# A change to a kernel

A Trainium2 kernel in raw Bass. Each change is traced through the code before it is run; then its result is given, and at the end why.

## The inputs

From the reference program:

~~~python
D_MODEL = 1024
BATCH = 1
SEQ = 512
DEPTH = 2
N_MIXERS = 2
N_CONV_LAYERS = (DEPTH + 1) // 2
N_ATTN_LAYERS = DEPTH // 2
CONV_WIDTH = 3
N_HEADS = 16
HEAD_DIM = D_MODEL // N_HEADS
GRID_W = 64
WIN_H_MAX = 8
WIN_W = 16
D_FF = 4 * D_MODEL
NORM_EPS = 1e-6
kernel_name = "hybrid_shortconv_natten2d_encoder"
_drawn_inputs = setup_inputs
def setup_inputs(seed: int = 0) -> dict:
    key = jax.random.key(seed)
    ks = jax.random.split(key, 16)
    d = D_MODEL
    f32 = jnp.float32
    nrm = lambda k, shp, s: jax.random.normal(k, shp, f32) * s
    return {
        "x": nrm(ks[0], (BATCH, SEQ, d), 1.0),
        "norm_mix": 1.0 + nrm(ks[1], (DEPTH, d), 0.05),
        "conv_w_in": nrm(ks[2], (N_CONV_LAYERS, d, 3 * d), d ** -0.5),
        "conv_w": nrm(ks[3], (N_CONV_LAYERS, CONV_WIDTH, d), CONV_WIDTH ** -0.5),
        "conv_w_out": nrm(ks[4], (N_CONV_LAYERS, d, d), d ** -0.5),
        "attn_w_qkv": nrm(ks[5], (N_ATTN_LAYERS, d, 3 * d), d ** -0.5),
        "attn_rpb": nrm(ks[6], (N_ATTN_LAYERS, N_HEADS, 2 * WIN_H_MAX - 1, 2 * WIN_W - 1), 0.5),
        "attn_w_o": nrm(ks[7], (N_ATTN_LAYERS, d, d), d ** -0.5),
        "norm_mlp": 1.0 + nrm(ks[8], (DEPTH, d), 0.05),
        "mlp_w_up": nrm(ks[9], (DEPTH, d, D_FF), d ** -0.5),
        "mlp_w_down": nrm(ks[10], (DEPTH, D_FF, d), D_FF ** -0.5),
        "norm_final": 1.0 + nrm(ks[11], (d,), 0.05),
    }
def setup_inputs(seed=0):
    import zlib
    import numpy as np
    out = dict(_drawn_inputs(seed))
    spreads = {}
    factors = {}
    for name, (base, spread) in spreads.items():
        noise = np.random.default_rng([zlib.crc32(name.encode()), seed]).standard_normal(out[name].shape)
        drawn = base * np.exp(spread * noise) if base else spread * noise
        out[name] = __import__('jax').numpy.asarray(drawn.astype(out[name].dtype))
    for name, factor in factors.items():
        out[name] = (out[name] * factor).astype(out[name].dtype)
    return out
~~~

## The kernel

This version passes the check below. Parts that the changes do not touch are left out, as marked.

~~~python
import concourse.bass as bass
from concourse import mybir
from contextlib import ExitStack
P = 128
D = 1024
SEQ = 512
KT = D // P
HEADS = 16
HD = D // HEADS
ROWS, GW, WIN = 8, 64, 16
CHUNKS = 4
EPS = 1e-6
# ... lines 13 to 15 left out
W_OUT = 24
W_MLP0 = 38
# ... lines 18 to 24 stand in the diff
NORMAL = ("P1", "P2", "P6", "P5", "P7", "P3", "P4")
# ... lines 26 to 31 stand in the diff
BY_UNIT = (0, 1, CHUNKS + 1)
FIRST_BANK = {"P1": 0, "P6": 0, "P7": 0, "P4": 0, "P5": 2, "P3": 2, "P2": 4}
UP_BANK = {"P1": 6, "P6": 6, "P7": 6, "P4": 6, "P5": 2, "P3": 2, "P2": 0}
# ... lines 35 to 47 left out
MATRIX = [(W_OUT, LAST, False)]
# ... lines 49 to 54 left out
SEQ_ATTN = 8
Y_ROLES = ("Y11", "Y12", "Y21", "Y22")
LOAD_ORDER = ("Y12", "Y11", "Y22", "Y21")
# ... lines 58 to 78 left out
KEYS = [(0, 24), (8, 31), (24, 31), (40, 24)]
HALVES = [(0, 1), (3, 2)]
# ... lines 81 to 86 left out
def up_unit(n, m):
    return mlp_first(n, 0) + m
# ... lines 89 to 100 stand in the diff
def by_block(tc):
    return [t for t in range(N_SECOND) if t not in BY_UNIT].index(tc)
# ... lines 103 to 111 stand in the diff
    n = sum(2 for p in done if p != "P2" or tc in ENDS) + (2 if tc in ENDS and "P7" in done else 0)
    return adds_before(tc) + n
def first_bank(tc, name):
    return 2 if name == "P4" and tc in ENDS else FIRST_BANK[name]
def x_index(tc, pos):
# ... lines 117 to 123 stand in the diff
    with ctx:
        def sb(name, shape, dt=f32):
            return ctx.enter_context(nc.sbuf_tensor(name, shape, dt))
        def sem(name):
            return ctx.enter_context(nc.semaphore(name))
# ... lines 129 to 135 stand in the diff
        wl_all = sb("w_l", [P, SLOTS, D], f32r)
        hx = sb("hx", [P, 8 * D], f32r)
        big = sb("big", [P, 18 * D])
# ... lines 139 to 152 left out
        def second_form(t, w):
            return t[:, w % SLOTS, :].rearrange("p (k n) -> p k n", k=2)
        hraw = big[:, 0:4096].rearrange("p (k t) -> p k t", k=KT)
        S1 = big[:, 4096:5120].rearrange("p (k t) -> p k t", k=4)
        S2 = big[:, 5120:6144].rearrange("p (k t) -> p k t", k=4)
# ... lines 158 to 160 left out
        def block4(ap):
            return ap.rearrange("p (k t) -> p k t", k=4)
# ... lines 163 to 185 left out
        V_AT = [(v_tile[0], v_tile[1]), (v_shift[0], v_shift[1]), (v_shift[1], v_shift[2]),
                (v_shift[2], v_shift[3])]
        q_h, q_l, k_h, k_l = (sx[:, 4096 + 512 * i:4608 + 512 * i] for i in range(4))
        prob = [big[:, 15360 + PROB_W * n:15360 + PROB_W * (n + 1)] for n in range(2)]
        probT = [big[:, 4096 + D * n:4096 + D * (n + 1)] for n in range(2)]
        head_bias = [big[:, 2 * BIAS_W * n:2 * BIAS_W * (n + 1)].rearrange("p (h k) -> p h k", h=2) for n in range(2)]
# ... lines 192 to 197 stand in the diff
            else:
                slot = 3 if order_of(tc)[pos] == "P4" else pos % 3
            at = 2 * D * slot + (D if low else 0)
            return hx[:, at:at + D].rearrange("p (k t) -> p k t", k=4)
        banks = ctx.enter_context(nc.psum_tensor("bank", [P, 4096], f32))
        bank = [banks[:, 512 * b:512 * b + 512] for b in range(8)]
# ... lines 204 to 215 stand in the diff
        def k_bank(j):
            return 1 if j else 6
        def up_bank(n, m):
            return norm_banks(2 * n + 1, 0)[m] if m < 4 else 6 + m % 2
        def score_at(half, n):
            first, width = (0 if n == 0 else ROWS * KEYS[HALVES[half][0]][1]), ROWS * KEYS[HALVES[half][n]][1]
            return slice(first, first + width)
        def prob_at(half, par_, n):
            at = score_at(half, n)
            offset = par_ * PROB_W // 2
# ... lines 226 to 231 stand in the diff
        xs_in = sem("xs_in")
        par_in = sem("par_in")
        gb_in = sem("gb_in")
        y_first = {role: sem(f"{role}_first") for role in Y_ROLES}
        y_in = {role: sem(f"{role}_in") for role in Y_ROLES}
# ... lines 237 to 254 left out
        w_split = sem("w_split")
        unit_done = sem("unit_done")
        tile_done = sem("tile_done")
        taken = sem("taken")
        chain = sem("chain")
# ... lines 260 to 275 left out
        adds = sem("adds")
# ... lines 277 to 299 left out
        s_done = sem("s_done")
        s_free = sem("s_free")
# ... lines 302 to 305 left out
        t_done = sem("t_done")
        pt_ready = sem("pt_ready")
# ... lines 308 to 315 stand in the diff
            return par[:, (5 + n) * KT + m:(5 + n) * KT + m + 1]
        def loaded(q, role):
            return (y_in[role], 16 * q) if q else (y_first[role], 16)
        def source(w):
# ... lines 320 to 325 left out
            role, there, count = {"P1": ("Y11", *loaded(q, "Y11")), "P2": ("Y21", *loaded(q, "Y21")),
# ... lines 327 to 336 left out
        def block_count(tc, name):
            order = order_of(tc)
# ... lines 339 to 344 left out
        def _(sp):
            sp.dma_start(par[:], small).then_inc(par_in, 16)
            for k in range(KT):
# ... lines 348 to 367 stand in the diff
                        sp.wait_ge(x_lo, 19 * by_unit(1 if q == 2 else CHUNKS + 1) + 16)
                    else:
                        sp.wait_ge(w_split, part_end(q - 2, "P4"))
                    if was == "T2" and q != SEQ_ATTN:
                        sp.wait_ge(t3_in, 16 * q)
                        sp.wait_ge(t4_in, 16 * q)
                    sp.dma_start(room[ROOMS[q][role]], blocks[q, Y_ROLES.index(role)]).then_inc(y_in[role], 16)
            load_ring(4, W_OUT + 4)
            load_matrix(1)
            load_ring(W_OUT + 4, W_OUT + 8)
# ... lines 378 to 386 stand in the diff
            sp.dma_start(out[1], xn[1]).then_inc(stored, 16)
            sp.wait_ge(out_ready, 1)
            sp.dma_start(out[0], xn[0]).then_inc(stored, 16)
            sp.wait_ge(out_act, 2)
            sp.dma_start(out[2][:, 512:D], xn[2][:, 512:D]).then_inc(stored, 16)
            for t in (2, 3):
                sp.wait_ge(out_ready, t)
                sp.dma_start(out[t][:, 0:512], xn[t][:, 0:512]).then_inc(stored, 16)
            sp.wait_ge(stored, 16 * 5)
        @block.gpsimd
        def _(pool):
            def add_sums(q):
                at = ROOMS[q]
                pool.wait_ge(t_sum, 2 * q + 2)
                pool.wait_ge(w_split, part_end(q, "P1"))
                pool.dma_start(room[at["Y11"]], room[at["T2"]], accum_op=ALU.add).then_inc(t3_in, 16)
                pool.wait_ge(w_split, part_end(q, "P2"))
                pool.dma_start(room[at["Y21"]], room[at["T2"]], accum_op=ALU.add).then_inc(t4_in, 16)
# ... lines 405 to 423 left out
            for role in LOAD_ORDER:
                pool.dma_start(room[ROOMS[0][role]], blocks[0, Y_ROLES.index(role)]).then_inc(y_first[role], 16)
            pool.dma_start(gb[:], gains).then_inc(gb_in, 16)
            pool.wait_ge(rows_in, 16 * ROWS)
            pool.wait_ge(masked_out, 16 * KT)
            for c in range(WIN):
                for blk in (0, 1, 3):
                    col = WIN * blk + c
                    start = min(max(col - WIN // 2, 0), GW - WIN)
                    at, first = start - KEYS[blk][0], start - col + WIN - 1
# ... lines 434 to 440 stand in the diff
            for half in range(2):
                pool.wait_ge(v_got, 4 * (half + 1))
                f = slice(512 * half, 512 * half + 512)
# ... lines 444 to 465 left out
        def _(pe):
            def three(dst, sh, sl, mh, ml, start, stop, again=False):
                nc.tensor.matmul(dst, sh, mh, start=start, stop=False, skip_group_check=again)
                nc.tensor.matmul(dst, sh, ml, start=False, stop=False, skip_group_check=again)
                return nc.tensor.matmul(dst, sl, mh, start=False, stop=stop, skip_group_check=again)
            def unit(w, b, half=None, ready=None, ks=range(KT)):
                wh, wl = first_form(wh_all, w), first_form(wl_all, w)
# ... lines 473 to 481 left out
            def transposes(n, half):
                for t in range(2):
                    pe.wait_ge(xn_odd if t else xn_even, 2 * (n - 1) + half + 1)
                    for k in range(KT):
                        b = norm_banks(n, half)[k // 2]
                        at = 256 * (k % 2) + P * t
                        last = nc.tensor.transpose(bank[b][:, at:at + P], xn[2 * half + t][:, P * k:P * k + P], ident[:])
                        if t and k % 2:
                            last.then_inc(tr_done, 1)
# ... lines 491 to 597 left out
            def values_unit(w, tiles, banks, ready):
                wh, wl = second_form(wh_all, w), second_form(wl_all, w)
# ... lines 600 to 609 left out
            def scores(half, j):
# ... lines 611 to 613 left out
                for n, b in enumerate(HALVES[half]):
                    c0, nk = KEYS[b]
                    keys = slice(ROWS * c0, ROWS * (c0 + nk))
                    for q, k in ((q_h, k_h), (q_h, k_l), (q_l, k_h)):
                        for par_ in range(2):
                            rows = slice(HD * par_, HD * par_ + HD)
# ... lines 620 to 622 left out
            def prob_transposes(half, j):
                if j == 0:
                    pe.wait_ge(banks_zero, 2)
                pe.wait_ge(p_ready, 2 * j + (half + 1))
                pe.wait_ge(pt_ready, 2 * j + half)
                pe.wait_ge(pt_ready_o, 2 * j + half)
                for par_ in range(2):
                    for n, b in enumerate(HALVES[half]):
                        at = prob_at(half, par_, n).start
                        for c, (_, width) in enumerate(CHUNKS_OF[b]):
                            t = 2 * n + c
                            last = nc.tensor.transpose(tposed[par_][0:width, P * t:P * t + P],
                                                       prob[half][:, at + P * c:at + P * c + width], ident[:])
                last.then_inc(t_done, 1)
            def values(half, j):
# ... lines 638 to 644 stand in the diff
                    for c in range(2):
                        for par_ in range(2):
# ... lines 647 to 662 stand in the diff
            pe.wait_ge(piece_hi, 1)
            pe.wait_ge(a_hi, 1)
# ... lines 665 to 715 left out
            for j in range(KT - 1):
# ... lines 717 to 722 left out
                pe.wait_ge(s_free, 2 * j + 2)
                unit(W_QK + 2 * j + 3, k_bank(j + 1))
                prob_transposes(1, j)
# ... lines 726 to 772 stand in the diff
            def hi(w):
                if w >= W_END:
                    return
                src, there, count = source(w)
                act.wait_ge(there, count)
                act.wait_ge(unit_done, w - 3)
                nc.scalar.activation(wh_all[:, w % SLOTS, :], src, ACT.Copy).then_inc(w_hi, 1)
            def x_first(tc, m):
                act.wait_ge(h_ready, 8 * by_unit(tc) + m + 1)
                if tc and m in (0, 4):
                    act.wait_ge(unit_done, product_end(tc - 1, 3 + m // 4))
# ... lines 784 to 790 left out
            def x_rest(tc, pos):
                src = {"P7": hraw[:, 0:4, 256:512], "P3": hraw[:, 4:8, 0:256], "P4": hraw[:, 4:8, 256:512]}[order_of(tc)[pos]]
# ... lines 793 to 795 left out
            def squares(n, t, part):
                cols = slice(0, D) if part is None else slice(512 * part, 512 * part + 512)
                junk = xn[t][:, cols]
                nc.scalar.activation(junk, xs[:, t, cols], ACT.Square,
                                     accum_out=sqa[:, n - 1, part or 0, t:t + 1]).then_inc(sq_acc, 1)
# ... lines 801 to 816 left out
            def a_round(n, half):
                at = slice(256 * half, 256 * half + 256)
                for k in range(KT):
                    act.wait_ge(tr_done, 8 * (n - 1) + 4 * half + k // 2 + 1)
                    src = bank[norm_banks(n, half)[k // 2]][:, 256 * (k % 2):256 * (k % 2) + 256]
                    nc.scalar.activation(a_h[:, k, at], src, ACT.Copy, scale=gain(n, k)).then_inc(a_hi, 1)
            def x_block(tc, name):
                pos = pos_of(tc, name)
                if name in ("P5", "P6", "P7", "P3"):
                    act.wait_ge(sb_ready, 4 * by_block(tc) + {"P5": 1, "P7": 2, "P6": 3, "P3": 4}[name])
                else:
                    act.wait_ge(xb_ready, 4 * by_block(tc) + {"P4": 1, "P1": 2, "P2": 4}[name])
                if name != "P4" and pos >= 3:
                    act.wait_ge(unit_done, product_end(tc, pos - 3))
# ... lines 831 to 836 stand in the diff
                act.wait_ge(c_relu, 4 * tb + i + 1)
                nc.scalar.activation(dst, dst, ACT.Square).then_inc(xb_ready, 1)
            def up_seven(n, c):
                tb, tc = 3 * n + c - 1, 1 + CHUNKS * n + c
                first = MATRIX[7 * n + 2 * c][0]
                for pos in range(7):
# ... lines 843 to 846 left out
                    act.wait_ge(unit_done, first + 2 * pos + 2)
# ... lines 848 to 855 left out
                    elif pos == 3:
                        nc.scalar.activation(X_BLOCK["X11"], up_pair("P5"), ACT.Copy).then_inc(up_copy, 1)
# ... lines 858 to 864 left out
                        act.wait_ge(c_sum, 3 * tb + 3)
                        relu_square(tb, 2, X_BLOCK["X21"], X_BLOCK["X21"])
# ... lines 867 to 872 stand in the diff
                for pos in range(7 if n is None else 5):
                    for u in range(2):
# ... lines 875 to 880 stand in the diff
                        if pos < 2:
                            x_rest(tc, pos + 4)
                        if pos == pos_of(tc, "P6"):
# ... lines 884 to 889 left out
                act.wait_ge(adds, adds_after(tc, "P3"))
# ... lines 891 to 953 left out
            act.wait_ge(raw_in[0], 16)
            act.wait_ge(wave_done, 1)
            nc.scalar.activation(wh_all[:, 0, 0:512], raw_all[:, 0:512], ACT.Copy).then_inc(half_hi, 1)
            act.wait_ge(var_ready, 1)
            nc.scalar.activation(tok[:, 1, :], tok[:, 0, :], ACT.Sqrt).then_inc(std_ready, 1)
            act.wait_ge(unit_done, 1)
            nc.scalar.activation(wh_all[:, 0, 512:1024], raw_all[:, 512:1024], ACT.Copy).then_inc(w_hi, 1)
            for w in range(5, W_B + 4):
                hi(w)
            for m in range(KT):
                hi(W_B + m + 4)
# ... lines 965 to 970 stand in the diff
                hi(W_V + i + 4)
                if i in (0, 3, 7):
                    half = 0 if i < 7 else 1
                    for t in ((0, 1) if i == 0 else (2, 3) if i == 3 else range(4)):
                        if i == 0:
                            act.wait_ge(v_done, 1)
                        else:
                            act.wait_ge(unit_done, W_V + i + 1)
                        nc.scalar.activation(v_tile[t][:, 512 * half:512 * half + 512], bank[V_BANKS[half][t]][:],
                                             ACT.Copy).then_inc(v_got, 1)
            def round_q(j):
                act.wait_ge(unit_done, W_QK + 2 * j + 1)
                nc.scalar.activation(q_h, bank[q_bank(j)][:], ACT.Copy, scale=HD ** -0.5).then_inc(qk_hi, 1)
            def round_k(j):
                act.wait_ge(unit_done, W_QK + 2 * j + 2)
                nc.scalar.activation(k_h, bank[k_bank(j)][:], ACT.Copy).then_inc(qk_hi, 1)
# ... lines 987 to 990 left out
            for j in range(KT):
# ... lines 992 to 998 left out
                                                        accum_out=stat[:, half, 2, q:q + 1])
                    last.then_inc(exp_done, 1)
# ... lines 1001 to 1036 stand in the diff
        @block.vector
        def _(dve):
            steps = [0]
            def link(instruction):
                steps[0] = steps[0] + 1
                instruction.then_inc(chain, 1)
                dve.wait_ge(chain, steps[0])
            def lo(w):
                if w >= W_END:
                    return
                s = w % SLOTS
                src, _, _ = source(w)
                dve.wait_ge(w_hi, w + 1)
                nc.vector.tensor_tensor(wl_all[:, s, :], src, wh_all[:, s, :].bitcast(f32), ALU.subtract).then_inc(w_split, 1)
# ... lines 1051 to 1074 left out
            def x_rest(tc, pos):
                src = {"P7": hraw[:, 0:4, 256:512], "P3": hraw[:, 4:8, 0:256], "P4": hraw[:, 4:8, 256:512]}[order_of(tc)[pos]]
# ... lines 1077 to 1084 left out
                    nc.vector.tensor_tensor(room[at["Y12"]], room[at["Y12"]], room[at["Y11"]], ALU.subtract).then_inc(t_sum, 1)
# ... lines 1086 to 1090 left out
                    nc.vector.tensor_tensor(room[at["T2"]], room[at["Y12"]], room[at["Y22"]], ALU.subtract).then_inc(t_sum, 1)
# ... lines 1092 to 1101 left out
                    link(nc.vector.tensor_tensor(t0, t0, u_part("P1", False).bitcast(f32), ALU.subtract))
                elif i == 2:
                    nc.vector.tensor_tensor(t0, t0, u_part("P1", True).bitcast(f32), ALU.subtract).then_inc(in_sum, 1)
# ... lines 1105 to 1169 left out
            def add(index, t, f, b):
                if index > 1:
                    dve.wait_ge(adds, index - 1)
                cols = slice(512 * f, 512 * f + 512)
                nc.vector.tensor_tensor(xs[:, t, cols], bank[b][:], xs[:, t, cols], ALU.add).then_inc(adds, 1)
# ... lines 1175 to 1420 left out
            def soft_scores(half, j):
# ... lines 1422 to 1425 left out
                for par_ in range(2):
                    for n, b in enumerate(HALVES[half]):
                        q = 2 * par_ + n
                        last = nc.vector.tensor_tensor_reduce(
                            out=prob[half][:, prob_at(half, par_, n)], in0=score[half][par_][:, score_at(half, n)],
                            in1=head_bias[j % 2][:, par_, BIAS_AT[b]:BIAS_AT[b] + ROWS * KEYS[b][1]],
                            scale=1.0, scalar=-3e38, op0=ALU.add, op1=ALU.max,
# ... lines 1433 to 1437 left out
            def normalise(half, j):
                done = 2 * j + (half + 1)
                dve.wait_ge(exp_done, done)
                nc.vector.reciprocal(stat[:, half, 3, :], stat[:, half, 2, :]).then_inc(inv_ready, 1)
                dve.wait_ge(inv_ready, done)
                for par_ in range(2):
                    for n in range(2):
                        t = prob[half][:, prob_at(half, par_, n)]
                        q = 2 * par_ + n
                        last = nc.vector.tensor_scalar(t, t, stat[:, half, 3, q:q + 1], None, ALU.mult)
                last.then_inc(p_ready, 1)
            def evacuate(half, j):
                dve.wait_ge(t_done, 2 * j + (half + 1))
                nc.vector.tensor_copy(probT[half][:, 512:1024], tposed[1][:]).then_inc(pt_ready_o, 1)
            def take_q(j):
                dve.wait_ge(qk_hi, 2 * j + 1)
                nc.vector.scalar_tensor_tensor(out=q_l, in0=bank[q_bank(j)][:], scalar=HD ** -0.5, in1=q_h.bitcast(f32),
                                               op0=ALU.mult, op1=ALU.subtract).then_inc(taken, 1)
            def take_k(j):
                dve.wait_ge(qk_hi, 2 * j + 2)
                nc.vector.tensor_tensor(k_l, bank[k_bank(j)][:], k_h.bitcast(f32), ALU.subtract).then_inc(taken, 1)
            take_q(0)
# ... lines 1460 to 1502 stand in the diff
           mlp_w_up, mlp_w_down, norm_final):
    import numpy as np
# ... lines 1505 to 1509 left out
    def wide(w, rows, cols):
        block = w[2 * P * rows:2 * P * (rows + 1), 512 * cols:512 * (cols + 1)]
        return block.reshape(2, P, 512).transpose(1, 0, 2).reshape(P, 1024)
    def quarters(w):
        return [np.concatenate([wide(w, 2 * a, b), wide(w, 2 * a + 1, b)], axis=1) for a in range(2) for b in range(2)]
    w_in, w_qkv = conv_w_in[0], attn_w_qkv[0]
    order = []
    for m in range(KT):
        order += [units(w_in, 0, KT + m), units(w_in, 0, 2 * KT + m)]
    order += [units(w_in, 0, m) for m in range(KT)]
    order += [units(mlp_w_up[0], 0, m) for m in range(KT)]
    w_v = w_qkv[:, 2 * D:]
# ... lines 1522 to 1528 stand in the diff
    sevens = [conv_w_out[0]]
    for n in range(2):
# ... lines 1531 to 1535 left out
    blocks = np.stack([np.stack(quarters(w)) for w in sevens])
    x_tok = x[0].reshape(ROWS, GW, D).transpose(1, 0, 2).reshape(4, P, D)
    x_t = x[0].reshape(ROWS, GW, D).transpose(2, 1, 0).reshape(KT, P, SEQ)
# ... lines 1539 to 1545 stand in the diff
    args = [nc.dram_tensor(name, a.shape, mybir.dt.from_np(a.dtype), kind="ExternalInput").ap()
            for name, a in arrays.items()]
# ... lines 1548 to 1551 left out
~~~

## The check

Each version is built for the chip and then run in the instruction-level simulator with its race detector on. The run must end, and the outputs must be finite and agree with the reference within bounds. A version can fail by a data race, a semaphore race, a deadlock, NaN or inf, wrong values, a read of memory that it has not written, or a refusal by the build. The simulator fills memory that was never written with NaN and refuses most reads of bytes that still belong to an earlier tile.

## Change 1, to the kernel above

~~~diff
--- before.py
+++ after.py
@@ -18,7 +18,7 @@
 W_V = W_MLP0 + MLP_UNITS
 W_QK = W_V + 8
 W_WO = W_QK + 16
-W_MLP1 = W_WO + 8
+W_MLP1 = W_WO + 14
 W_END = W_MLP1 + MLP_UNITS
 SLOTS = 4
 X_SLOTS = 4
@@ -26,6 +26,9 @@
 LAST = ("P1", "P2", "P5", "P6", "P3", "P7", "P4")
 INNER = ("P1", "P5", "P6", "P2", "P7", "P3", "P4")
 INNER_LAST = ("P1", "P5", "P6", "P2", "P3", "P7", "P4")
+WO_ORDER = ("P1", "P7", "P4", "P6", "P5", "P2", "P3")
+WO_PART = {"P1": "Y11", "P7": "T3", "P4": "T4", "P6": "T2", "P5": "T1", "P2": "Y21", "P3": "Y22"}
+WO_BANK = {"P1": (0, 2), "P6": (0, 2), "P7": (3, 1), "P4": (3, 1), "P5": (7, 4), "P3": (7, 4), "P2": (5, 6)}
 N_SECOND = 1 + 2 * CHUNKS
 ENDS = (0, CHUNKS, 2 * CHUNKS)
 STARTS = (0, 1, CHUNKS + 1)
@@ -89,12 +92,14 @@
 def ring_of(w):
     if w < W_OUT:
         return w
-    for first, at in ((W_MLP0, W_OUT), (W_MLP1, W_OUT + 40)):
+    for first, at in ((W_MLP0, W_OUT), (W_MLP1, W_OUT + 46)):
         if first <= w < first + 8:
             return at + w - first
     if W_V <= w < W_MLP1:
         return W_OUT + 8 + w - W_V
     return None
+def wo_unit(name):
+    return W_WO + 2 * WO_ORDER.index(name)
 UNIT_OF_RING = [w for w in range(W_END) if ring_of(w) is not None]
 def by_unit(tc):
     return BY_UNIT.index(tc)
@@ -103,9 +108,9 @@
 def adds_before(tc):
     if tc == 0:
         return 0
-    return 16 + 12 * (tc - 1) if tc <= CHUNKS else 16 + 12 * CHUNKS + 4 + 8 + 12 * (tc - 1 - CHUNKS)
+    return 16 + 12 * (tc - 1) if tc <= CHUNKS else 16 + 12 * CHUNKS + 4 + 18 + 12 * (tc - 1 - CHUNKS)
 ADDS_WO = 16 + 12 * CHUNKS + 4
-SQ_PER = (6, 6, 4, 6)
+SQ_PER = (6, 6, 6, 6)
 def adds_after(tc, name):
     order = order_of(tc)
     done = order[:order.index(name) + 1]
@@ -117,7 +122,7 @@
     return X_SLOT_OF.get(order_of(tc)[pos], pos)
 def product_end(tc, pos):
     return second_first(tc) + 2 * pos + 2
-def encoder(nc, x, x_tok, wave, weights, blocks, small, gains, rpb, out):
+def encoder(nc, x, x_tok, wave, weights, blocks, wo, small, gains, rpb, out):
     f32, f32r = mybir.dt.float32, mybir.dt.float32r
     ALU, ACT = mybir.AluOpType, mybir.ActivationFunctionType
     ctx = ExitStack()
@@ -129,7 +134,7 @@
         xs = sb("xs", [P, 4, D])
         a_h = sb("a_h", [P, KT, SEQ], f32r)
         a_l = sb("a_l", [P, KT, SEQ], f32r)
-        with nc.sbuf_tensor("raw", [P, 4 * D], f32) as raw_all:
+        with nc.sbuf_tensor("raw", [P, 6 * D], f32) as raw_all:
             pass
         sx = sb("sx", [P, 6 * D], f32r)
         wh_all = sb("w_h", [P, SLOTS, D], f32r)
@@ -192,6 +197,18 @@
         BIAS_AT = [0, 8 * 24, 8 * 24, 8 * 55]
         h_h = hx[:, 0:4096].rearrange("p (k t) -> p k t", k=KT)
         h_l = hx[:, 4096:8192].rearrange("p (k t) -> p k t", k=KT)
+        h_raw = big[:, 8192:10240].rearrange("p (k t) -> p k t", k=4)
+        s_raw = {"S1": h_raw[:, :, 0:256], "S2": h_raw[:, :, 256:512], "S4": block4(big[:, 14336:15360])}
+        s3_room = s_raw["S4"]
+        negated = raw_all[:, 4 * D:6 * D]
+        def s_part(name, low):
+            k, t = {"S1": (0, 0), "S2": (4, 0), "S4": (0, 256)}[name]
+            return (a_l if low else a_h)[:, k:k + 4, t:t + 256]
+        def wo_part(name, low):
+            if name in ("P5", "P6", "P3"):
+                return s_part({"P5": "S1", "P6": "S2", "P3": "S4"}[name], low)
+            k, t = {"P1": (0, 256), "P7": (0, 0), "P4": (4, 0), "P2": (4, 256)}[name]
+            return (h_l if low else h_h)[:, k:k + 4, t:t + 256]
         def x_part(tc, pos, low):
             if tc in BY_UNIT:
                 slot = (7 * tc + x_index(tc, pos)) % X_SLOTS
@@ -204,12 +221,12 @@
         def up_pair(name):
             return block4(banks[:, 512 * UP_BANK[name]:512 * UP_BANK[name] + 1024])
         score, tposed, attn_out = [bank[2:4], [bank[1], bank[7]]], bank[4:6], bank[6]
+        attn_last = bank[7]
         sums, spread = bank[7][:, 0:4], bank[6]
         def norm_banks(n, half):
             if n == 3:
-                return [(0, 1, 2, 7), (3, 4, 5, 6)][half]
+                return [(0, 2, 3, 1), (4, 5, 6, 7)][half]
             return [(4, 5, 6, 7), (2, 3, 0, 1)][half]
-        WO_BANKS = [(0, 1, 7, 2), (3, 4, 5, 6)]
         V_BANKS = [(4, 5, 6, 7), (0, 1, 2, 3)]
         def q_bank(j):
             return 0 if j else 7
@@ -226,6 +243,7 @@
             return slice(offset + at.start, offset + at.stop)
         rows_dram = nc.dram_tensor("bias_rows", [HEADS, ROWS, 31, ROWS], f32, kind="Internal").ap()
         bias_dram = nc.dram_tensor("bias_tiles", [P, HEADS, BIAS_W], f32, kind="Internal").ap()
+        wo_sums = nc.dram_tensor("wo_sums", [4, P, 2 * D + 16], f32, kind="Internal").ap()[:, :, 0:2 * D]
         raw_in = [sem(f"raw_in{s}") for s in range(4)]
         first_in = [sem(f"first_in{k}") for k in range(KT)]
         x_in = [sem(f"x_in{m}") for m in range(KT)]
@@ -308,8 +326,21 @@
         pt_ready_o = sem("pt_ready_o")
         pv_done = sem("pv_done")
         hh_hi = sem("hh_hi")
+        raw_h = sem("raw_h")
+        hh_lo = sem("hh_lo")
+        attn_free = sem("attn_free")
+        s3_ready = sem("s3_ready")
+        s3_hi = sem("s3_hi")
+        s3_lo = sem("s3_lo")
+        s2_last = sem("s2_last")
+        s_hi = {name: sem(f"{name}_hi") for name in ("S1", "S2", "S4")}
+        s_lo = {name: sem(f"{name}_lo") for name in ("S1", "S2", "S4")}
+        wo_in = sem("wo_in")
+        wo_neg = sem("wo_neg")
+        wo_copy = sem("wo_copy")
+        wo_stored = sem("wo_stored")
+        wo_sum = sem("wo_sum")
         qk_hi = sem("qk_hi")
-        hh_ready = sem("hh_ready")
         def gain(n, m):
             return par[:, n * KT + m:n * KT + m + 1]
         def tap(n, m):
@@ -348,20 +379,30 @@
                 sp.dma_start(xT[:, k, :], x[k]).then_inc(x_in[k], 16)
                 if k:
                     sp.dma_start(raw_all[:, 4 * P * k:4 * P * (k + 1)], wave[k]).then_inc(first_in[k], 16)
+            def ring_source(r):
+                w = UNIT_OF_RING[r]
+                if not W_WO <= w < W_MLP1:
+                    return weights[r if w < W_WO else r - 14]
+                pos, u = divmod(w - W_WO, 2)
+                part, at = WO_PART[WO_ORDER[pos]], slice(D * u, D * u + D)
+                return wo[Y_ROLES.index(part)][:, at] if part in Y_ROLES else wo_sums[int(part[1]) - 1][:, at]
             def load_ring(first, last):
                 for r in range(first, last):
                     sp.wait_ge(w_split, UNIT_OF_RING[r - 4] + 1)
-                    sp.dma_start(raw_all[:, D * (r % 4):D * (r % 4 + 1)], weights[r]).then_inc(raw_in[r % 4], 16)
+                    if UNIT_OF_RING[r] == W_WO:
+                        sp.wait_ge(wo_sum, 16 * 4)
+                    sp.dma_start(raw_all[:, D * (r % 4):D * (r % 4 + 1)], ring_source(r)).then_inc(raw_in[r % 4], 16)
                     if r == 16:
                         sp.wait_ge(ssq_added, KT - 1)
                         for t in range(4):
                             sp.dma_start(xs[:, t, :], x_tok[t]).then_inc(xs_in, 16)
-            def load_matrix(q):
+            def load_matrix(q, roles=LOAD_ORDER):
                 before = {at: role for role, at in ROOMS[q - 1].items()}
-                for role in LOAD_ORDER:
+                for role in roles:
                     was = before[ROOMS[q][role]]
                     if q == SEQ_ATTN:
                         sp.wait_ge(pv_done, 2 * KT)
+                        sp.wait_ge(s_lo["S4"], 2)
                     elif was != "free":
                         sp.wait_ge(w_split, part_end(q - 1, LAST_USE[was]))
                     elif q in (2, SEQ_ATTN + 1):
@@ -378,9 +419,11 @@
             for q in range(2, SEQ_ATTN):
                 load_matrix(q)
             sp.wait_ge(unit_done, MATRIX[SEQ_ATTN - 1][0])
-            load_ring(W_OUT + 8, W_OUT + 40)
-            load_matrix(SEQ_ATTN)
-            load_ring(W_OUT + 40, W_OUT + 48)
+            ends = [ring_of(W_MLP1) + i for i in (-2, 0, 1, 3, 8)]
+            load_ring(W_OUT + 8, ends[0])
+            for i, role in enumerate(LOAD_ORDER):
+                load_matrix(SEQ_ATTN, (role,))
+                load_ring(ends[i], ends[i + 1])
             for q in range(SEQ_ATTN + 1, N_MATRIX):
                 load_matrix(q)
             sp.wait_ge(out_act, 1)
@@ -434,7 +477,23 @@
                     dst = bias_dram[8 * c:8 * c + 8, :, BIAS_AT[blk] + 8 * at:BIAS_AT[blk] + 8 * at + 128]
                     src = rows_dram[:, :, first:first + WIN, :].rearrange("h r c k -> r h (c k)")
                     pool.dma_start(dst, src).then_inc(tiles_in, 16)
-            for q in range(SEQ_ATTN):
+            pool.dma_start(negated, wo[0]).then_inc(wo_in, 16)
+            for t, role in ((0, "Y12"), (2, "Y11"), (3, "Y21")):
+                pool.dma_start(wo_sums[t], wo[Y_ROLES.index(role)]).then_inc(wo_copy, 16)
+            pool.wait_ge(wo_copy, 16 * 3)
+            pool.wait_ge(wo_neg, 1)
+            pool.dma_start(wo_sums[0], negated, accum_op=ALU.add).then_inc(wo_sum, 16)
+            pool.wait_ge(wo_sum, 16)
+            pool.dma_start(negated, wo[3]).then_inc(wo_in, 16)
+            add_sums(0)
+            pool.wait_ge(wo_neg, 2)
+            pool.dma_start(wo_sums[1], negated).then_inc(wo_stored, 16)
+            pool.wait_ge(wo_stored, 16)
+            pool.dma_start(wo_sums[1], wo_sums[0], accum_op=ALU.add).then_inc(wo_sum, 16)
+            pool.wait_ge(wo_sum, 16 * 2)
+            for t in (2, 3):
+                pool.dma_start(wo_sums[t], wo_sums[1], accum_op=ALU.add).then_inc(wo_sum, 16)
+            for q in range(1, SEQ_ATTN):
                 add_sums(q)
             pool.wait_ge(w_split, second_first(CHUNKS) + 14)
             pool.memset(v_shift[3][HD:P, :], 0.0).then_inc(shift_zero, 1)
@@ -638,7 +697,10 @@
                 pe.wait_ge(pt_ready, 2 * j + (half + 1))
                 pe.wait_ge(pt_ready_o, 2 * j + (half + 1))
                 if half == 0:
-                    pe.wait_ge(hh_ready, j)
+                    if j <= 4:
+                        pe.wait_ge(hh_hi, j)
+                    else:
+                        pe.wait_ge(attn_free, j - 4)
                     pe.wait_ge(shift_zero, 1)
                     pe.wait_ge(v_in, 16 * 7 * (1 if j < 4 else 2))
                 for n, b in enumerate(HALVES[half]):
@@ -647,16 +709,23 @@
                             rows = slice(HD * par_, HD * par_ + HD)
                             feats = slice(P * j + HD * par_, P * j + HD * par_ + HD)
                             at = 512 * par_ + P * (2 * n + c)
-                            last = nc.tensor.matmul(attn_out[rows, P * b:P * b + P], V_AT[b][c][:, feats],
+                            dst = attn_last if j == KT - 1 and half else attn_out
+                            last = nc.tensor.matmul(dst[rows, P * b:P * b + P], V_AT[b][c][:, feats],
                                                     probT[half][:, at:at + P], start=c == 0, stop=c == 1)
                 last.then_inc(pv_done, 1)
-            def o_step(i, j, t):
-                w, k, b = W_WO + i, 2 * i + j, WO_BANKS[0][t]
+            def o_step(name, k, t):
+                w = wo_unit(name) + k // 2
                 wh, wl = second_form(wh_all, w), second_form(wl_all, w)
+                xh, xl = wo_part(name, False), wo_part(name, True)
                 pe.wait_ge(w_split, w + 1)
-                pe.wait_ge(hh_ready, k + 1)
-                return three(bank[b][:], h_h[:, k, P * t:P * t + P], h_l[:, k, P * t:P * t + P], wh[:, j, :], wl[:, j, :],
-                             k == 0, k == KT - 1)
+                return three(bank[WO_BANK[name][t]][:], xh[:, k, P * t:P * t + P], xl[:, k, P * t:P * t + P],
+                             wh[:, k % 2, :], wl[:, k % 2, :], k == 0 and name in ("P1", "P7", "P5", "P2"), k == 3, True)
+            def o_blocks(name, ks):
+                for k in ks:
+                    for t in range(2):
+                        last = o_step(name, k, t)
+                    if k % 2:
+                        last.then_inc(unit_done, 1)
             pe.wait_ge(const_ready, 3)
             for _ in range(11):
                 nc.tensor.matmul(bank[5][:, 0:P], ones[:], ident[:], start=True, stop=True)
@@ -726,47 +795,45 @@
                 values(0, j)
                 values(1, j)
             j = KT - 1
-            early = [(i, a, t) for t in range(3) for i in range(3) for a in range(2)]
             scores(0, j)
             scores(1, j)
-            for step in early[:6]:
-                o_step(*step)
+            pe.wait_ge(hh_lo, 4)
+            o_step("P1", 0, 0)
+            o_step("P1", 1, 0)
+            pe.wait_ge(s_free, 2 * KT - 1)
+            o_step("P1", 0, 1)
+            o_step("P1", 1, 1).then_inc(unit_done, 1)
+            o_blocks("P1", (2, 3))
+            prob_transposes(0, j)
             pe.wait_ge(s_free, 2 * KT)
-            for step in early[6:8]:
-                o_step(*step)
-            prob_transposes(0, j)
-            for step in early[8:16]:
-                o_step(*step)
+            pe.wait_ge(s3_lo, 4)
+            o_blocks("P7", range(4))
             prob_transposes(1, j)
-            for step in early[16:]:
-                o_step(*step)
             values(0, j)
-            for t in range(3):
-                o_step(3, 0, t)
+            pe.wait_ge(adds, ADDS_WO + 4)
+            pe.wait_ge(hh_lo, 7)
+            o_blocks("P4", range(3))
             values(1, j)
-            for i in range(3):
-                o_step(i, 0, 3)
-                o_step(i, 1, 3).then_inc(unit_done, 1)
-            o_step(3, 0, 3)
-            for t in range(4):
-                last = o_step(3, 1, t)
-            last.then_inc(unit_done, 1)
-            for half in range(2):
-                for i in range(4):
-                    w = W_WO + 4 + i
-                    wh, wl = second_form(wh_all, w), second_form(wl_all, w)
-                    pe.wait_ge(w_split, w + 1)
-                    for a in range(2):
-                        k = 2 * i + a
-                        for t in (2 * half, 2 * half + 1):
-                            last = three(bank[WO_BANKS[1][t]][:], h_h[:, k, P * t:P * t + P],
-                                         h_l[:, k, P * t:P * t + P], wh[:, a, :], wl[:, a, :], k == 0, k == KT - 1)
-                    if half:
-                        last.then_inc(unit_done, 1)
-                    if half and i == 2:
-                        transposes(3, 0)
-                if half == 0:
-                    last.then_inc(tile_done, 1)
+            pe.wait_ge(hh_lo, 8)
+            o_blocks("P4", (3,))
+            pe.wait_ge(adds, ADDS_WO + 2)
+            pe.wait_ge(s_lo["S2"], 2)
+            o_blocks("P6", range(4))
+            pe.wait_ge(s_lo["S1"], 2)
+            pe.wait_ge(attn_free, 4)
+            o_blocks("P5", range(4))
+            pe.wait_ge(hh_lo, 9)
+            o_blocks("P2", range(4))
+            pe.wait_ge(adds, ADDS_WO + 12)
+            pe.wait_ge(s_lo["S4"], 2)
+            pe.wait_ge(w_split, W_MLP1)
+            for k in range(4):
+                last = o_step("P3", k, 0)
+            last.then_inc(tile_done, 1)
+            transposes(3, 0)
+            for k in range(4):
+                last = o_step("P3", k, 1)
+            last.then_inc(unit_done, 2)
             mlp(1)
         @block.scalar
         def _(act):
@@ -831,6 +898,7 @@
                 nc.scalar.activation(x_part(tc, pos, False), block_source(tc, pos), ACT.Copy).then_inc(xb_hi, 1)
             def in_round(n, i):
                 act.wait_ge(in_sum, 4 * n + i + 1)
+                act.wait_ge(wo_stored, 16)
                 nc.scalar.activation(u_part(IN_ORDER[i], False), sum_raw[(1, 0, 1, 0)[i]], ACT.Copy).then_inc(in_hi, 1)
             def relu_square(tb, i, src, dst):
                 nc.scalar.activation(dst, src, ACT.Relu).then_inc(c_relu, 1)
@@ -867,6 +935,9 @@
                     else:
                         relu_square(tb, 3, up_pair("P4"), X_BLOCK["X12"])
                         x_block(tc, "P6")
+            def negate(i):
+                act.wait_ge(wo_in, 16 * (i + 1))
+                nc.scalar.activation(negated, negated, ACT.Copy, scale=-1.0).then_inc(wo_neg, 1)
             def second(tc):
                 first, n = second_first(tc), {0: 1, CHUNKS: 2, 2 * CHUNKS: 4}.get(tc)
                 order = order_of(tc)
@@ -875,6 +946,8 @@
                         hi(first + 2 * pos + u + 4)
                         if (pos, u) == (0, 0) and tc in BY_UNIT:
                             x_sums(tc, 3)
+                    if tc == 0 and pos == 2:
+                        negate(1)
                     if tc in BY_UNIT:
                         if tc and pos == 4:
                             in_round((tc - 1) // CHUNKS, 2)
@@ -965,6 +1038,8 @@
                 x_first(0, m)
                 if m > 4:
                     x_sums(0, m - 5)
+                if m == 3:
+                    negate(0)
             second(0)
             mlp(0)
             for i in range(8):
@@ -1001,36 +1076,70 @@
                 def evacuate(half):
                     act.wait_ge(t_done, 2 * j + (half + 1))
                     nc.scalar.activation(probT[half][:, 0:512], tposed[0][:], ACT.Copy).then_inc(pt_ready, 1)
+                def s3_round(k):
+                    act.wait_ge(s3_ready, k + 1)
+                    nc.scalar.activation(h_h[:, k, 0:256], s3_room[:, k, :], ACT.Copy).then_inc(s3_hi, 1)
+                def s_round(name, ks):
+                    nc.scalar.activation(s_part(name, False)[:, ks, :], s_raw[name][:, ks, :], ACT.Copy).then_inc(s_hi[name], 1)
                 exps(0)
                 exps(1)
-                if j < KT - 1:
-                    act.wait_ge(s_done, 2 * j + 2)
-                    round_q(j + 1)
-                    hi(W_QK + 2 * j + 6)
+                if j == KT - 1:
+                    break
+                act.wait_ge(s_done, 2 * j + 2)
+                round_q(j + 1)
+                hi(W_QK + 2 * j + 6)
+                if 0 < j < 5:
+                    s3_round(j - 1)
                 evacuate(0)
-                if j < KT - 1:
-                    round_k(j + 1)
+                round_k(j + 1)
                 evacuate(1)
-                if j < KT - 1:
-                    hi(W_QK + 2 * j + 7)
+                hi(W_QK + 2 * j + 7)
                 act.wait_ge(pv_done, 2 * j + 2)
-                nc.scalar.activation(h_h[:, j, :], attn_out[:], ACT.Copy).then_inc(hh_hi, 1)
-            for i in range(4):
-                hi(W_WO + i + 4)
-            act.wait_ge(adds, ADDS_WO + 6)
+                if j < 4:
+                    nc.scalar.activation(h_raw[:, j, :], attn_out[:], ACT.Copy).then_inc(raw_h, 1)
+                    nc.scalar.activation(h_h[:, j, 256:512], attn_out[:, 256:512], ACT.Copy).then_inc(hh_hi, 1)
+                else:
+                    nc.scalar.activation(h_h[:, j, :], attn_out[:], ACT.Copy).then_inc(hh_hi, 1)
+            hi(W_WO + 4)
+            act.wait_ge(attn_free, 3)
+            act.wait_ge(unit_done, W_WO)
+            s_round("S2", slice(0, 3))
+            evacuate(0)
+            hi(W_WO + 5)
+            s_round("S1", slice(0, 3))
+            s_round("S4", slice(0, 3))
+            hi(W_WO + 6)
+            hi(W_WO + 7)
+            evacuate(1)
+            act.wait_ge(pv_done, 2 * KT - 1)
+            nc.scalar.activation(h_h[:, KT - 1, 0:256], attn_out[:, 0:256], ACT.Copy).then_inc(hh_hi, 1)
+            act.wait_ge(s2_last, 1)
+            s_round("S2", slice(3, 4))
+            s_round("S1", slice(3, 4))
+            hi(W_WO + 8)
+            act.wait_ge(pv_done, 2 * KT)
+            nc.scalar.activation(h_h[:, KT - 1, 256:512], attn_last[:, 256:512], ACT.Copy).then_inc(hh_hi, 1)
+            act.wait_ge(attn_free, 4)
+            s_round("S4", slice(3, 4))
+            for w in range(W_WO + 9, W_WO + 14):
+                hi(w)
+            act.wait_ge(adds, ADDS_WO + 12)
             squares(3, 0, None)
             squares(3, 1, None)
             root(3, 0)
+            hi(W_WO + 14)
             normalised(3, 0)
-            hi(W_WO + 8)
-            hi(W_WO + 9)
+            hi(W_WO + 15)
             a_round(3, 0)
-            hi(W_WO + 10)
-            hi(W_WO + 11)
-            act.wait_ge(adds, ADDS_WO + 8)
-            squares(3, 2, None)
-            squares(3, 3, None)
+            act.wait_ge(adds, ADDS_WO + 16)
+            squares(3, 2, 0)
+            squares(3, 3, 0)
+            hi(W_WO + 16)
+            for t in range(2):
+                act.wait_ge(adds, ADDS_WO + 17 + t)
+                squares(3, 2 + t, 1)
             root(3, 1)
+            hi(W_WO + 17)
             normalised(3, 2)
             a_round(3, 1)
             mlp(1)
@@ -1460,43 +1569,120 @@
             lo(W_QK + 3)
             take_k(0)
             lo(W_QK + 4)
-            for j in range(KT):
+            def h_rest(j, at, src=attn_out):
+                dve.wait_ge(hh_hi, j + 1 + at.start // 256)
+                nc.vector.tensor_tensor(h_l[:, j, at], src[:, at], h_h[:, j, at].bitcast(f32),
+                                        ALU.subtract).then_inc(hh_lo, 1)
+            def s1_sum(k):
+                link(nc.vector.tensor_tensor(s_raw["S1"][:, k, :], attn_out[:, 0:256], s_raw["S1"][:, k, :], ALU.add))
+            def s2_sum(k):
+                return nc.vector.tensor_tensor(s_raw["S2"][:, k, :], s_raw["S2"][:, k, :], s_raw["S1"][:, k, :], ALU.subtract)
+            def s4_sum(k):
+                dve.wait_ge(s3_lo, 4)
+                src = attn_last if k == 3 else attn_out
+                nc.vector.tensor_tensor(s_raw["S4"][:, k, :], src[:, 256:512], s_raw["S2"][:, k, :],
+                                        ALU.add).then_inc(attn_free, 1)
+            def s_rest(name, ks):
+                dve.wait_ge(s_hi[name], 1 if ks.start == 0 else 2)
+                nc.vector.tensor_tensor(s_part(name, True)[:, ks, :], s_raw[name][:, ks, :],
+                                        s_part(name, False)[:, ks, :].bitcast(f32), ALU.subtract).then_inc(s_lo[name], 1)
+            def s3_rest(k):
+                dve.wait_ge(s3_hi, k + 1)
+                nc.vector.tensor_tensor(h_l[:, k, 0:256], s3_room[:, k, :], h_h[:, k, 0:256].bitcast(f32),
+                                        ALU.subtract).then_inc(s3_lo, 1)
+            for j in range(KT - 1):
                 soft_scores(0, j)
                 soft_scores(1, j)
                 normalise(0, j)
-                lo(W_QK + 2 * j + 5) if j < KT - 1 else lo(W_WO + 3)
+                lo(W_QK + 2 * j + 5)
                 evacuate(0, j)
                 normalise(1, j)
-                if j < KT - 1:
-                    take_q(j + 1)
-                    lo(W_QK + 2 * j + 6)
+                take_q(j + 1)
+                lo(W_QK + 2 * j + 6)
+                if 0 < j < 5:
+                    s3_rest(j - 1)
                 evacuate(1, j)
-                if j < KT - 1:
-                    take_k(j + 1)
-                dve.wait_ge(hh_hi, j + 1)
-                nc.vector.tensor_tensor(h_l[:, j, :], attn_out[:], h_h[:, j, :].bitcast(f32), ALU.subtract).then_inc(hh_ready, 1)
-            for i in range(4):
-                lo(W_WO + i + 4)
+                take_k(j + 1)
+                if j < 4:
+                    dve.wait_ge(raw_h, j + 1)
+                    nc.vector.tensor_tensor(s3_room[:, j, :], h_raw[:, j, 0:256], h_raw[:, j, 256:512],
+                                            ALU.subtract).then_inc(s3_ready, 1)
+                    dve.wait_ge(hh_hi, j + 1)
+                    nc.vector.tensor_tensor(h_l[:, j, 256:512], h_raw[:, j, 256:512], h_h[:, j, 256:512].bitcast(f32),
+                                            ALU.subtract).then_inc(hh_lo, 1)
+                else:
+                    h_rest(j, slice(0, 512))
+                    s1_sum(j - 4)
+                    link(s2_sum(j - 4))
+                    s4_sum(j - 4)
+            j = KT - 1
+            soft_scores(0, j)
+            soft_scores(1, j)
+            normalise(0, j)
+            lo(W_WO + 3)
+            normalise(1, j)
+            evacuate(0, j)
+            dve.wait_ge(unit_done, W_WO + 2)
+            for t in range(2):
+                add(ADDS_WO + 1 + t, 2 + t, 0, WO_BANK["P1"][t])
+            lo(W_WO + 4)
+            s_rest("S2", slice(0, 3))
+            lo(W_WO + 5)
             dve.wait_ge(unit_done, W_WO + 4)
-            for t in range(4):
-                add(ADDS_WO + t, t, 0, WO_BANKS[0][t])
-            dve.wait_ge(tile_done, 3)
             for t in range(2):
-                add(ADDS_WO + 4 + t, t, 1, WO_BANKS[1][t])
+                add(ADDS_WO + 3 + t, t, 1, WO_BANK["P7"][t])
+            evacuate(1, j)
+            dve.wait_ge(hh_hi, KT)
+            s1_sum(3)
+            s2_sum(3).then_inc(s2_last, 1)
+            h_rest(j, slice(0, 256))
+            lo(W_WO + 6)
+            lo(W_WO + 7)
+            s_rest("S2", slice(3, 4))
+            s_rest("S1", slice(0, 3))
+            s_rest("S1", slice(3, 4))
+            h_rest(j, slice(256, 512), attn_last)
+            dve.wait_ge(s2_last, 1)
+            s4_sum(3)
+            s_rest("S4", slice(0, 3))
+            s_rest("S4", slice(3, 4))
+            lo(W_WO + 8)
+            dve.wait_ge(unit_done, W_WO + 6)
+            for t in range(2):
+                add(ADDS_WO + 5 + t, t, 0, WO_BANK["P4"][t])
+            lo(W_WO + 9)
+            dve.wait_ge(unit_done, W_WO + 8)
+            for t in range(2):
+                add(ADDS_WO + 7 + t, t, 1, WO_BANK["P6"][t])
+            for t in range(2):
+                add(ADDS_WO + 9 + t, t, 0, WO_BANK["P6"][t])
+            lo(W_WO + 10)
+            lo(W_WO + 11)
+            dve.wait_ge(unit_done, W_WO + 10)
+            for t in range(2):
+                add(ADDS_WO + 11 + t, t, 1, WO_BANK["P5"][t])
+            for t in range(2):
+                add(ADDS_WO + 13 + t, 2 + t, 1, WO_BANK["P6"][t])
+            lo(W_WO + 12)
+            lo(W_WO + 13)
             variance(3, 0)
             inverse_rms(3, 0)
             normalised(3, 1)
-            lo(W_WO + 8)
-            lo(W_WO + 9)
+            lo(W_WO + 14)
+            dve.wait_ge(unit_done, W_WO + 12)
+            for t in range(2):
+                add(ADDS_WO + 15 + t, 2 + t, 0, WO_BANK["P2"][t])
             a_rest(3, 0)
-            lo(W_WO + 10)
-            dve.wait_ge(unit_done, W_WO + 8)
-            for t in range(2, 4):
-                add(ADDS_WO + 4 + t, t, 1, WO_BANKS[1][t])
-            lo(W_WO + 11)
+            lo(W_WO + 15)
+            dve.wait_ge(tile_done, 3)
+            add(ADDS_WO + 17, 2, 1, WO_BANK["P3"][0])
+            dve.wait_ge(unit_done, W_MLP1)
+            add(ADDS_WO + 18, 3, 1, WO_BANK["P3"][1])
+            lo(W_WO + 16)
             variance(3, 1)
             inverse_rms(3, 1)
             normalised(3, 3)
+            lo(W_WO + 17)
             a_rest(3, 1)
             mlp(1)
 def kernel(x, norm_mix, conv_w_in, conv_w, conv_w_out, attn_w_qkv, attn_rpb, attn_w_o, norm_mlp,
@@ -1522,7 +1708,6 @@
     order += [wide(w_v, i, b) for b in range(2) for i in range(4)]
     for j in range(KT):
         order += [units(w_qkv, 0, j), units(w_qkv, 0, KT + j)]
-    order += [wide(attn_w_o[0], i, b) for b in range(2) for i in range(4)]
     order += [units(mlp_w_up[1], 0, m) for m in range(KT)]
     weights = np.stack(order)
     wave = np.stack(order[:4]).reshape(4, P, KT, P).transpose(2, 1, 0, 3).reshape(KT, P, 4 * P)
@@ -1539,7 +1724,8 @@
     vectors = [norm_mix[0], norm_mlp[0], norm_mix[1], norm_mlp[1], norm_final, *conv_w[0]]
     small = np.stack(vectors).reshape(8, KT, P).transpose(2, 0, 1).reshape(P, 8 * KT)
     gains = np.broadcast_to(norm_final, (P, D))
-    arrays = {"x": x_t, "x_tok": x_tok, "wave": wave, "weights": weights, "blocks": blocks, "small": small,
+    arrays = {"x": x_t, "x_tok": x_tok, "wave": wave, "weights": weights, "blocks": blocks,
+              "wo": np.stack(quarters(attn_w_o[0])), "small": small,
               "gains": gains, "rpb": attn_rpb[0].transpose(0, 2, 1)}
     arrays = {name: np.ascontiguousarray(a) for name, a in arrays.items()}
     nc = bacc.Bacc("TRN2", target_bir_lowering=False, num_devices=1, dynamic_dma_scratch_size=8192)
~~~

### Trace

1. The hunks, in order.
- `W_MLP1 = W_WO + 14`: output projection grows from 8 to 14 weight units. `WO_ORDER`, `WO_PART` and `WO_BANK` name seven products, their operands and banks.
- `ring_of` offset 46; `adds_before` +18; `SQ_PER` third entry 6.
- `raw` becomes 6*D wide. It is freed at once, so `sx` (6*D) lies over it.
- New views: `h_raw` (big 8192:10240), `s3_room`/S4 (big 14336:15360), `negated` (raw 4096:6144), `wo_part`. `norm_banks(3,·)` is permuted.
- DRAM `wo_sums`; new semaphores; `hh_ready` goes.
- SP: `ring_source`, interleaved `load_matrix(8)`. Pool: builds `wo_sums`.
- PE: `values` waits, `attn_last` (bank 7), seven-product sequence. ACT and DVE: matching rounds, sums and adds. Host: `wo` array.

2. Ring numbers. W_V maps to ring 32, W_QK to 40, W_WO to 56, and 14 units reach 70 = `W_OUT + 46`. The host stack is 24 + 8 + 8 + 16 = 56 entries, then MLP1, so `weights[r - 14]` gives 56 for r = 70. `ends` is 68, 70, 71, 73, 78, which covers 70..77 without a gap.

3. Is the algebra right? Let a11 = tokens 256:512 k 0:4, a12 = the same tokens k 4:8, a21 and a22 = tokens 0:256. Pool builds T1 = Y12−Y11, then sums[1] = T1−Y22, sums[2] = Y11+sums[1], sums[3] = Y21+sums[1]: the last three are negated Winograd sums. `s2_sum` gives a11−S1 = −S2, and `s3_room` gives a21−a11 = −S3. So P6 and P7 have two negations each, P4 one, which makes the sum P1 + P6 + P7 + P4 correct. `s4_sum` adds a12 to −S2, giving S4.

4. Adds. P1 goes to tiles 2,3 f0; P7 to 0,1 f1; bank (3,1) holding P7+P4 to 0,1 f0; bank (0,2) holding P1+P6 to 0,1 both halves and 2,3 f1; P5 to 0,1 f1; P2 to 2,3 f0; P5+P3 to 2,3 f1. Each output quarter receives exactly its terms. The count is 8 pairs plus 2 = 18, matching `adds_before`.

5. PSUM accumulation. Only P1, P7, P5, P2 start. P6 continues banks 0,2, P4 continues 3,1, P3 continues 7,4. No other start falls in those banks between: transposes(·,7) use 4,5 and values use 6 and 7, before P5 starts. PE waits `adds` +2, +4, +12 before continuing, so each partial was read first. The Trainium skill's PSUM page says engine writes and reads leave the bits alone.

6. Bank reuse. Bank 2 waits `s_free` 15, banks 3 and 1 wait 16. Bank 7 under P5 waits `attn_free` 4, after `h_rest(j, slice(256, 512), attn_last)` on DVE and ACT's read behind `hh_hi` 9. Bank 6 under P2 waits `hh_lo` 9. `attn_out` for j = 5,6,7 waits `attn_free` 1,2,3, the last DVE read of j−1; for j ≤ 4 ACT alone read it, and `hh_hi` ≥ j covers that.

7. Semaphore totals. `hh_lo`: 4 + 3 + 2 = 9. `hh_hi`: the same, and `h_rest` asks 8 and 9. `s3_lo` reaches 4 at j = 4 before `s4_sum(0)`. `unit_done` over the projection: six times 2, plus `then_inc(unit_done, 2)`, = 14. A compute increment of 2 is a question: the skill's front page speaks of compute semaphores by 1, as against 16 for a DMA. It states a unit of counting and shows no refusal of 2; this stays a small risk of H.

8. Could the tail deadlock? ACT `hi(W_WO+4)` needs P1's first unit, which needs `s_free` 15. DVE waits `unit_done` W_WO+2 with units 0,1 split. P7 needs `lo(W_WO+3)`, issued earlier. ACT `evacuate(0)` follows PE's transposes after P1. ACT `hi(7)` needs P7, `evacuate(1)` follows. DVE `hh_hi` 8 needs `pv_done` 15, whose waits are met. P4 k=0..2 needs `lo(5)`, done. `hi(8)` needs P4's first unit, issued before `values(1)`. `s_lo["S4"]` 2 precedes `lo(8)`, so SP's matrix load passes before ring 68,69. `hi(13)` needs P5 only; `hi(16)` needs P3's end, which follows transposes fed by `normalised(3,0)` and `(3,1)`, both earlier. No cycle.

9. `a_h`/`a_l` reuse. `s_round("S2")` waits `unit_done` W_WO, so the last query/key unit has read `a`. `a_round(3,0)` writes columns 0:256 (S1, S2) after transposes issued behind P5 and P6. S4 sits in 256:512, used by both of P3's tiles; of the norm's writes only `a_round(3,1)` and `a_rest(3,1)` touch it, after `adds` +18.

10. Transposes(3,0) into banks 0,2,3,1: DVE's adds 7..14 precede `variance(3,0)`, and ACT's `normalised(3,0)` depends on that chain. Squares of tiles 0,1 wait +12, when both quarters are complete. Six squares match the new `SQ_PER`; `variance` is left out.

11. `negated` is sx 4096:6144, q/k and apparently `u_part`. `in_round` waits `wo_stored` 16, after both DMA reads of it. Each accumulate waits for the full count of the earlier DMAs on its bytes, as the DMA page's accumulate warning demands. The second load of `negated` follows `wo_sum` 16. ACT's `negate(0)` blocks on Pool's bias work, whose waits on `rows_in` and `masked_out` are met by DMAs in left-out lines.

12. `h_raw` at big 8192:10240: whose bytes? V_AT keeps `v_tile[0..1]` and four `v_shift` tiles, 6144 words; 6144:15360 minus the new views is exactly that. So `h_raw` probably lies on `v_tile[2..3]`, dead once shifted. ACT writes `h_raw[:, 1, :]` after `pv_done` 4, and PE has then waited only `v_in` 112, the first feature half. Do the second half's shift DMAs read those columns unordered? Their issue, and any wait on `v_in` by Pool before the bias loads, is in lines left out, as are the addresses. One semaphore serving both halves makes a Pool wait between them likely. This is open, possible B.

13. Matrix load 8 over the S regions: `sp.wait_ge(s_lo["S4"], 2)` follows the S1 and S2 rests on DVE, and `pv_done` 16 covers the probabilities.

14. Weighing: algebra, counts, banks and the wait graph close on printed lines. The riskiest new access is ACT's early write of `h_raw`, with the printed lines showing the `pv_done` wait to close only the first half; next the increment of 2. Neither is shown to fail. The forecast is a pass, with a data race as the chief alternative.

Verdict before the run: it passes the check (chance of passing: 62 in 100).

### Result

The version passed the check. It also gave the right result on a Trainium2 chip.

## Why change 1 passed

A near version failed with a data race:

~~~text
PsumBankConflict: PSUM bank conflict (core 0): Activation READ(bank) and the earlier DVE READ(bank) both use PSUM bank 6, partitions 0-31, and nothing orders them: the earlier instruction is DVE instruction #839 and engine Activation is only synchronized with DVE instructions through #830.
Prior Instruction I-10745 : DVE TensorTensor wait:S[pv_done]>=15 out=[dt.float32@big_set+9728:[[18432, 128], [1, 256]]] in=[dt.float32@bank_set+3072:[[4096, 128], [1, 256]], dt.float32@big_set+9728:[[18432, 128], [1, 256]]] op=AluOpType.add  update:S[chain]++1
[cut]
~~~

From that version to this one:

~~~diff
--- before.py
+++ after.py
@@ -222,4 +222,5 @@
             return block4(banks[:, 512 * UP_BANK[name]:512 * UP_BANK[name] + 1024])
         score, tposed, attn_out = [bank[2:4], [bank[1], bank[7]]], bank[4:6], bank[6]
+        attn_last = bank[7]
         sums, spread = bank[7][:, 0:4], bank[6]
         def norm_banks(n, half):
@@ -709,5 +710,6 @@
                             feats = slice(P * j + HD * par_, P * j + HD * par_ + HD)
                             at = 512 * par_ + P * (2 * n + c)
-                            last = nc.tensor.matmul(attn_out[rows, P * b:P * b + P], V_AT[b][c][:, feats],
+                            dst = attn_last if j == KT - 1 and half else attn_out
+                            last = nc.tensor.matmul(dst[rows, P * b:P * b + P], V_AT[b][c][:, feats],
                                                     probT[half][:, at:at + P], start=c == 0, stop=c == 1)
                 last.then_inc(pv_done, 1)
@@ -819,7 +821,7 @@
             o_blocks("P6", range(4))
             pe.wait_ge(s_lo["S1"], 2)
+            pe.wait_ge(attn_free, 4)
             o_blocks("P5", range(4))
             pe.wait_ge(hh_lo, 9)
-            pe.wait_ge(attn_free, 4)
             o_blocks("P2", range(4))
             pe.wait_ge(adds, ADDS_WO + 12)
@@ -1117,5 +1119,5 @@
             hi(W_WO + 8)
             act.wait_ge(pv_done, 2 * KT)
-            nc.scalar.activation(h_h[:, KT - 1, 256:512], attn_out[:, 256:512], ACT.Copy).then_inc(hh_hi, 1)
+            nc.scalar.activation(h_h[:, KT - 1, 256:512], attn_last[:, 256:512], ACT.Copy).then_inc(hh_hi, 1)
             act.wait_ge(attn_free, 4)
             s_round("S4", slice(3, 4))
@@ -1568,7 +1570,7 @@
             take_k(0)
             lo(W_QK + 4)
-            def h_rest(j, at):
+            def h_rest(j, at, src=attn_out):
                 dve.wait_ge(hh_hi, j + 1 + at.start // 256)
-                nc.vector.tensor_tensor(h_l[:, j, at], attn_out[:, at], h_h[:, j, at].bitcast(f32),
+                nc.vector.tensor_tensor(h_l[:, j, at], src[:, at], h_h[:, j, at].bitcast(f32),
                                         ALU.subtract).then_inc(hh_lo, 1)
             def s1_sum(k):
@@ -1578,5 +1580,6 @@
             def s4_sum(k):
                 dve.wait_ge(s3_lo, 4)
-                nc.vector.tensor_tensor(s_raw["S4"][:, k, :], attn_out[:, 256:512], s_raw["S2"][:, k, :],
+                src = attn_last if k == 3 else attn_out
+                nc.vector.tensor_tensor(s_raw["S4"][:, k, :], src[:, 256:512], s_raw["S2"][:, k, :],
                                         ALU.add).then_inc(attn_free, 1)
             def s_rest(name, ks):
@@ -1630,5 +1633,5 @@
                 add(ADDS_WO + 3 + t, t, 1, WO_BANK["P7"][t])
             evacuate(1, j)
-            dve.wait_ge(pv_done, 2 * KT - 1)
+            dve.wait_ge(hh_hi, KT)
             s1_sum(3)
             s2_sum(3).then_inc(s2_last, 1)
@@ -1639,5 +1642,5 @@
             s_rest("S1", slice(0, 3))
             s_rest("S1", slice(3, 4))
-            h_rest(j, slice(256, 512))
+            h_rest(j, slice(256, 512), attn_last)
             dve.wait_ge(s2_last, 1)
             s4_sum(3)
~~~

The near version broke at the last attention block's result in PSUM, which ACT rounds and DVE sums. In the near version DVE waited only `dve.wait_ge(pv_done, 2 * KT - 1)`. Its `s1_sum(3)` could then read bank 6 while ACT made the `h_h[:, KT - 1, 0:256]` copy behind the same 15. The message fixes the DVE side: `pv_done` >= 15, an add, `bank_set+3072` (bank 6), `big_set+9728` (8192 + 3·512). It does not name the ACT instruction. The printed code leaves only the first copy: the second comes after `act.wait_ge(s2_last, 1)`, which follows the sum, and ACT's read for j = 6 is ordered before `pv_done` 15 by `hh_hi` and `attn_free`.

The rule is from the PSUM skill page and the message agrees: two engines on one bank and quadrant collide, read against read included.

Now `dve.wait_ge(hh_hi, KT)` starts DVE's reads after that copy's increment, the eighth (4 + 3 + 1). That wait alone would leave ACT's second copy and PE's `values(1, j)` beside DVE's bank 6 reads (not run). `dst = attn_last if j == KT - 1 and half else attn_out` sends that half to bank 7. There `h_rest` waits `hh_hi` 9, and `pe.wait_ge(attn_free, 4)` now stands before P5, which reuses bank 7.

The trace in hindsight. Step 6 came nearest: it closes reuse of banks 6 and 7 by PE with the right counts. It does not ask about the ACT and DVE reads of bank 6 against each other, and `dve.wait_ge(hh_hi, KT)` is not quoted as their order; step 7 only counts `hh_hi`, and step 8 meets the wait for 8 only as a link in the deadlock check. So the pass was forecast without closing the pair that failed in the near version.

Step 7's doubt is settled: `then_inc(unit_done, 2)` was accepted. Step 12 placed `h_raw` over `v_tile[2..3]` and guessed a Pool wait from left-out lines; the race detector reported nothing there, though the layout stays unprinted. Steps 10 and 11 also lean on left-out bodies (`variance`, Pool's earlier waits).

To carry over. When a change makes both ACT and DVE read one PSUM result, check that a semaphore orders the two reads within each bank and quadrant; waiting on the same matmul increment orders neither read against the other.
